# Page loading for the decode batches unrolled, with the next batch's first key pages loaded earlier, and the gate copies moved within the attention steps

A Trainium2 kernel in raw Bass, reviewed for correctness before it was run.

## The reference

~~~python
import jax, jax.numpy as jnp
from jax import lax
import numpy as np
D_MODEL = 1024
BATCH = 1
SEQ = 512
DEPTH = 1
DEC_BATCH = 8
DEC_SEQ = 4
PAST_LEN = 1024
PAGE_SIZE = 128
HEAD_DIM = 64
FOX_HEADS = 8
DSW_HEADS = 8
FOX_W = FOX_HEADS * HEAD_DIM
DSW_W = DSW_HEADS * HEAD_DIM
DSW_WINDOWS = (128, 512, 2048)
DSW_DILATIONS = (1, 4, 16)
DSW_TAPS = DSW_WINDOWS[0] // DSW_DILATIONS[0] + 1
DSW_MAX_WINDOW = max(DSW_WINDOWS)
FFN_HIDDEN = ((8 * D_MODEL + 3 * 256 - 1) // (3 * 256)) * 256
Q_BLOCK = 128
ROPE_THETA = 10000.0
RMS_EPS = 1e-6
SCALE = HEAD_DIM ** -0.5
FORGET_BIAS_BASE = 2.0
IN_SIZES = (FOX_W, FOX_W, FOX_W, FOX_HEADS, DSW_W, DSW_W, DSW_W, D_MODEL, D_MODEL)
IN_COLS = sum(IN_SIZES)
kernel_name = "fox_dilated_window_hybrid_step"
def rmsnorm(x, g):
    xf = x.astype(jnp.float32)
    y = xf * lax.rsqrt(jnp.mean(xf * xf, axis=-1, keepdims=True) + RMS_EPS)
    return (y * g.astype(jnp.float32)).astype(x.dtype)
def rope(x, pos):
    half = HEAD_DIM // 2
    inv = ROPE_THETA ** (-jnp.arange(half, dtype=jnp.float32) / half)
    ang = pos.astype(jnp.float32)[:, None] * inv[None, :]
    cos = jnp.cos(ang)[None, :, None, :]
    sin = jnp.sin(ang)[None, :, None, :]
    xf = x.astype(jnp.float32)
    x1, x2 = xf[..., :half], xf[..., half:]
    return jnp.concatenate([x1 * cos - x2 * sin, x2 * cos + x1 * sin], axis=-1).astype(x.dtype)
def project(x, pos, norm1_g, w_in, b_f, qn_f, kn_f, qn_d, kn_d):
    B, T, _ = x.shape
    z = rmsnorm(x, norm1_g) @ w_in
    splits = [int(v) for v in np.cumsum(IN_SIZES)[:-1]]
    qf, kf, vf, ff, qd, kd, vd, ga, gb = jnp.split(z, splits, axis=-1)
    qf = rmsnorm(qf.reshape(B, T, FOX_HEADS, HEAD_DIM), qn_f)
    kf = rmsnorm(kf.reshape(B, T, FOX_HEADS, HEAD_DIM), kn_f)
    vf = vf.reshape(B, T, FOX_HEADS, HEAD_DIM)
    logf = jax.nn.log_sigmoid((ff + b_f).astype(jnp.float32))
    qd = rope(rmsnorm(qd.reshape(B, T, DSW_HEADS, HEAD_DIM), qn_d), pos)
    kd = rope(rmsnorm(kd.reshape(B, T, DSW_HEADS, HEAD_DIM), kn_d), pos)
    vd = vd.reshape(B, T, DSW_HEADS, HEAD_DIM)
    return qf, kf, vf, logf, qd, kd, vd, ga, gb
def fox_prompt(q, k, v, logf):
    B, S, H, hd = q.shape
    nb = S // Q_BLOCK
    c = jnp.cumsum(logf, axis=1)
    cT = c.swapaxes(1, 2)
    qb = q.reshape(B, nb, Q_BLOCK, H, hd).swapaxes(0, 1)
    cb = cT.reshape(B, H, nb, Q_BLOCK).transpose(2, 0, 1, 3)
    kpos = jnp.arange(S)
    def block(args):
        i, qi, ci = args
        s = jnp.einsum('bqhd,bkhd->bhqk', qi, k).astype(jnp.float32) * SCALE
        s = s + ci[..., None] - cT[:, :, None, :]
        qpos = i * Q_BLOCK + jnp.arange(Q_BLOCK)
        s = jnp.where(kpos[None, :] <= qpos[:, None], s, -jnp.inf)
        p = jax.nn.softmax(s, axis=-1)
        return jnp.einsum('bhqk,bkhd->bqhd', p.astype(v.dtype), v)
    out = lax.map(block, (jnp.arange(nb), qb, cb))
    return out.swapaxes(0, 1).reshape(B, S, H, hd)
def fox_sample(q, k_new, v_new, lf_new, pool_k, pool_v, pool_lf, page_table):
    DB, T, H, hd = q.shape
    kp = pool_k[page_table].reshape(DB, -1, H, hd)
    vp = pool_v[page_table].reshape(DB, -1, H, hd)
    lp = pool_lf[page_table].reshape(DB, -1, H).astype(jnp.float32)
    P = kp.shape[1]
    k_all = jnp.concatenate([kp, k_new.astype(kp.dtype)], axis=1)
    v_all = jnp.concatenate([vp, v_new.astype(vp.dtype)], axis=1)
    c = jnp.cumsum(jnp.concatenate([lp, lf_new], axis=1), axis=1).swapaxes(1, 2)
    s = jnp.einsum('bqhd,bkhd->bhqk', q, k_all).astype(jnp.float32) * SCALE
    s = s + c[:, :, P:, None] - c[:, :, None, :]
    mask = jnp.arange(P + T)[None, :] <= (P + jnp.arange(T))[:, None]
    s = jnp.where(mask, s, -jnp.inf)
    p = jax.nn.softmax(s, axis=-1)
    return jnp.einsum('bhqk,bkhd->bqhd', p.astype(v_all.dtype), v_all)
def dsw_distances():
    return np.arange(DSW_TAPS)[None, :] * np.array(DSW_DILATIONS)[:, None]
def dilated_attend(q, kb, vb, idx, valid):
    kg = kb[:, idx]
    vg = vb[:, idx]
    s = jnp.einsum('bqhd,bgqnhd->bhgqn', q, kg).astype(jnp.float32) * SCALE
    s = jnp.where(valid[None, None], s, -jnp.inf)
    lse = jax.nn.logsumexp(s, axis=-1, keepdims=True)
    p = jnp.exp(s - lse)
    o = jnp.einsum('bhgqn,bgqnhd->bhgqd', p.astype(vb.dtype), vg)
    w = jax.nn.softmax(lse, axis=2)[..., 0]
    return jnp.einsum('bhgq,bhgqd->bqhd', w.astype(o.dtype), o)
def dsw_prompt(q, k, v):
    B, S, H, hd = q.shape
    nb = S // Q_BLOCK
    dist = dsw_distances()
    r = np.arange(Q_BLOCK)
    idx = jnp.asarray(DSW_MAX_WINDOW + r[None, :, None] - dist[:, None, :], jnp.int32)
    rel = jnp.asarray(r[None, :, None] - dist[:, None, :], jnp.int32)
    pad = ((0, 0), (DSW_MAX_WINDOW, 0), (0, 0), (0, 0))
    kp = jnp.pad(k, pad)
    vp = jnp.pad(v, pad)
    qb = q.reshape(B, nb, Q_BLOCK, H, hd).swapaxes(0, 1)
    def block(args):
        i, qi = args
        start = i * Q_BLOCK
        kband = lax.dynamic_slice_in_dim(kp, start, DSW_MAX_WINDOW + Q_BLOCK, axis=1)
        vband = lax.dynamic_slice_in_dim(vp, start, DSW_MAX_WINDOW + Q_BLOCK, axis=1)
        valid = (start + rel) >= 0
        return dilated_attend(qi, kband, vband, idx, valid)
    out = lax.map(block, (jnp.arange(nb), qb))
    return out.swapaxes(0, 1).reshape(B, S, H, hd)
def dsw_sample(q, k_new, v_new, buf_k, buf_v):
    L = buf_k.shape[1]
    T = q.shape[1]
    kb = jnp.concatenate([buf_k, k_new.astype(buf_k.dtype)], axis=1)
    vb = jnp.concatenate([buf_v, v_new.astype(buf_v.dtype)], axis=1)
    raw = L + np.arange(T)[None, :, None] - dsw_distances()[:, None, :]
    valid = jnp.asarray(raw >= 0)
    idx = jnp.asarray(np.maximum(raw, 0), jnp.int32)
    out = dilated_attend(q, kb, vb, idx, valid)
    return out, kb[:, -L:], vb[:, -L:]
def merge_ffn(x, of, od, ga, gb, w_o_fox, w_o_dsw, w_out, norm2_g, w_gate, w_up, w_down):
    B, T, _ = x.shape
    m = (jax.nn.sigmoid(ga) * (of.reshape(B, T, FOX_W) @ w_o_fox)
         + jax.nn.sigmoid(gb) * (od.reshape(B, T, DSW_W) @ w_o_dsw))
    h = x + m @ w_out
    u = rmsnorm(h, norm2_g)
    return h + (jax.nn.silu(u @ w_gate) * (u @ w_up)) @ w_down
def setup_inputs(seed: int = 0) -> dict:
    key = jax.random.key(seed)
    ks = iter(jax.random.split(key, 32))
    f32 = jnp.float32
    def nrm(shape, scale=1.0):
        return scale * jax.random.normal(next(ks), shape, f32)
    n_pages = PAST_LEN // PAGE_SIZE
    n_phys = (5 * DEC_BATCH * n_pages + 3) // 4
    win = min(DSW_MAX_WINDOW, PAST_LEN)
    inp = {}
    inp["x_prompt"] = nrm((BATCH, SEQ, D_MODEL))
    inp["x_sample"] = nrm((DEC_BATCH, DEC_SEQ, D_MODEL))
    inp["cache_k_fox"] = nrm((DEPTH, n_phys, PAGE_SIZE, FOX_HEADS, HEAD_DIM))
    inp["cache_v_fox"] = nrm((DEPTH, n_phys, PAGE_SIZE, FOX_HEADS, HEAD_DIM))
    inp["cache_logf_fox"] = jax.nn.log_sigmoid(
        FORGET_BIAS_BASE + 2.0 * jax.random.uniform(next(ks), (DEPTH, n_phys, PAGE_SIZE, FOX_HEADS), f32)
        + nrm((DEPTH, n_phys, PAGE_SIZE, FOX_HEADS), 0.5))
    inp["state_k_dsw"] = nrm((DEPTH, DEC_BATCH, win, DSW_HEADS, HEAD_DIM))
    inp["state_v_dsw"] = nrm((DEPTH, DEC_BATCH, win, DSW_HEADS, HEAD_DIM))
    inp["page_table"] = jax.random.permutation(next(ks), n_phys)[:DEC_BATCH * n_pages].reshape(
        DEC_BATCH, n_pages).astype(jnp.int32)
    inp["norm1_g"] = 1.0 + nrm((DEPTH, D_MODEL), 0.02)
    inp["w_in"] = nrm((DEPTH, D_MODEL, IN_COLS), D_MODEL ** -0.5)
    inp["b_f"] = FORGET_BIAS_BASE + 2.0 * jax.random.uniform(next(ks), (DEPTH, FOX_HEADS), f32)
    inp["q_norm_fox"] = 1.0 + nrm((DEPTH, HEAD_DIM), 0.02)
    inp["k_norm_fox"] = 1.0 + nrm((DEPTH, HEAD_DIM), 0.02)
    inp["q_norm_dsw"] = 1.0 + nrm((DEPTH, HEAD_DIM), 0.02)
    inp["k_norm_dsw"] = 1.0 + nrm((DEPTH, HEAD_DIM), 0.02)
    inp["w_o_fox"] = nrm((DEPTH, FOX_W, D_MODEL), FOX_W ** -0.5)
    inp["w_o_dsw"] = nrm((DEPTH, DSW_W, D_MODEL), DSW_W ** -0.5)
    inp["w_out"] = nrm((DEPTH, D_MODEL, D_MODEL), D_MODEL ** -0.5)
    inp["norm2_g"] = 1.0 + nrm((DEPTH, D_MODEL), 0.02)
    inp["w_gate"] = nrm((DEPTH, D_MODEL, FFN_HIDDEN), D_MODEL ** -0.5)
    inp["w_up"] = nrm((DEPTH, D_MODEL, FFN_HIDDEN), D_MODEL ** -0.5)
    inp["w_down"] = nrm((DEPTH, FFN_HIDDEN, D_MODEL), FFN_HIDDEN ** -0.5)
    return inp
def reference(x_prompt, x_sample, cache_k_fox, cache_v_fox, cache_logf_fox, state_k_dsw, state_v_dsw,
              page_table, norm1_g, w_in, b_f, q_norm_fox, k_norm_fox, q_norm_dsw, k_norm_dsw,
              w_o_fox, w_o_dsw, w_out, norm2_g, w_gate, w_up, w_down):
    S = x_prompt.shape[1]
    T = x_sample.shape[1]
    P = page_table.shape[1] * cache_k_fox.shape[2]
    Lp = min(DSW_MAX_WINDOW, S)
    pos_p = jnp.arange(S)
    pos_s = P + jnp.arange(T)
    hp, hs = x_prompt, x_sample
    kfp, vfp, lfp, kdp, vdp = [], [], [], [], []
    kfs, vfs, lfs, kds, vds = [], [], [], [], []
    for l in range(DEPTH):
        pw = (norm1_g[l], w_in[l], b_f[l], q_norm_fox[l], k_norm_fox[l], q_norm_dsw[l], k_norm_dsw[l])
        ow = (w_o_fox[l], w_o_dsw[l], w_out[l], norm2_g[l], w_gate[l], w_up[l], w_down[l])
        qf, kf, vf, lf, qd, kd, vd, ga, gb = project(hp, pos_p, *pw)
        of = fox_prompt(qf, kf, vf, lf)
        od = dsw_prompt(qd, kd, vd)
        kfp.append(kf); vfp.append(vf); lfp.append(lf)
        kdp.append(kd[:, S - Lp:]); vdp.append(vd[:, S - Lp:])
        hp = merge_ffn(hp, of, od, ga, gb, *ow)
        qf, kf, vf, lf, qd, kd, vd, ga, gb = project(hs, pos_s, *pw)
        of = fox_sample(qf, kf, vf, lf, cache_k_fox[l], cache_v_fox[l], cache_logf_fox[l], page_table)
        od, nbk, nbv = dsw_sample(qd, kd, vd, state_k_dsw[l], state_v_dsw[l])
        kfs.append(kf); vfs.append(vf); lfs.append(lf)
        kds.append(nbk); vds.append(nbv)
        hs = merge_ffn(hs, of, od, ga, gb, *ow)
    return (hp, hs,
            jnp.stack(kfp), jnp.stack(vfp), jnp.stack(lfp), jnp.stack(kdp), jnp.stack(vdp),
            jnp.stack(kfs), jnp.stack(vfs), jnp.stack(lfs), jnp.stack(kds), jnp.stack(vds))
_drawn_inputs = setup_inputs
def setup_inputs(seed=0):
    import zlib
    import numpy as np
    out = dict(_drawn_inputs(seed))
    spreads = {}
    factors = {'cache_logf_fox': 3.939,
     'norm1_g': 2.825,
     'q_norm_fox': 8.0,
     'k_norm_fox': 2.821,
     'q_norm_dsw': 8.0,
     'k_norm_dsw': 3.01,
     'norm2_g': 3.91}
    for name, (base, spread) in spreads.items():
        noise = np.random.default_rng([zlib.crc32(name.encode()), seed]).standard_normal(out[name].shape)
        drawn = base * np.exp(spread * noise) if base else spread * noise
        out[name] = __import__('jax').numpy.asarray(drawn.astype(out[name].dtype))
    for name, factor in factors.items():
        out[name] = (out[name] * factor).astype(out[name].dtype)
    return out
~~~

## The kernel before

This version passed the check below.

Parts that the change does not touch are left out, as marked.

~~~python
import concourse.bass as bass
from concourse import mybir
from contextlib import ExitStack
D, TP, DB, DS = 1024, 512, 8, 4
TS = DB * DS
T = TP + TS
HALF = T // 2
KT = D // 128
HD, H = 64, 8
W = H * HD
NPAIR = W // 128
FFN, KF = 2816, 22
PAST, PAGE = 1024, 128
NPG = PAST // PAGE
EPS = 1e-6
NEG = -1e30
PT_ = [128, 128, 128, 128, TS]
FOX, DSW = 0, 1
NCH = [NPG + 1, 6]
NALL = NCH[0] + NCH[1]
NKF = 3
KD = KF // 2
PASSES = ((0, 0), (0, 1), (1, 0))
COL_F, COL_G = 3 * W, 3 * W + H + 3 * W
BLOCKS = [W, 0, 3 * W + H + W, 3 * W + H, 2 * W, 3 * W + H + 2 * W]
C_ID, C_MEAN, C_ONE, C_TRI, C_NTRI, C_LC, C_COS, C_SIN, C_DM, C_FM = 0, 128, 256, 384, 512, 1408, 1920, 2240, 2560, 2584
C_END = 2588
def program(nc, x_prompt, x_sample, cache_k, cache_v, cache_lf, state_k, state_v, page_table, norm1_g, w_in, b_f,
# ... lines 29 to 31 left out
    ALU, ACT, AX = mybir.AluOpType, mybir.ActivationFunctionType, mybir.AxisListType
    ds = bass.ds
    ctx = ExitStack()
    with ctx:
        ctx.enter_context(nc.allow_non_contiguous_dma(reason="small parameter vectors"))
        names = set()
        def sem(name):
            return ctx.enter_context(nc.semaphore(name))
        ARENA = 53184
# ... lines 41 to 76 left out
        SEL = cur[0]
# ... lines 78 to 109 left out
        Z = cur[0]
        rows = put([4, 5, W], Z)
        xrow = put([5, D], Z)
        WQ = put([2, 4, W], Z + 10240)
# ... lines 114 to 127 left out
        AT = put([2, NPAIR, T], Z + 16896)
        kT = put([2 * NPAIR, T], Z + 21248)
        negc = put([H, TP], Z + 12544)
        PP = [put([2, TP], Z + at) for at in (2048, 3072, 33024)]
        PTs = put([2, 2, TP], Z + 30976)
        K0 = put([NPG, W], Z + 12544)
        WR = put([4, 1024], Z)
        WS = put_r("w_split", [2, 2, 1024], Z + 4096)
# ... lines 136 to 155 left out
        WSD = put_r("wd_split", [2, 2, KD * 128], Z)
        yT = put([2, T], X2at)
        yst = put([2, 5, 128], X2at + 1088)
        bank = [ctx.enter_context(nc.psum_tensor(f"bank{i}", [128, 512], f32)) for i in range(8)]
        def key_slot(ch):
            return ch % NKF if ch < NCH[0] else NKF + ch - NCH[0]
        def key_rows(ch):
            n = key_slot(ch)
            return Kr[:, n, :] if n < 5 else Kx[:, n - 5, :]
        TB = (0, 1, 3)
        TO = (0, 1, 4, 2, 3)
        GP = 7
        HALF_STEPS = [0]
        for e in (2, 3, 3, 2, 3, 3, 2, 3, 3, 2, 3, 3):
            HALF_STEPS.append(HALF_STEPS[-1] + e)
        NST = 32
        def at_step(n):
            return n // 4, 3 - n % 4
        def half_at(t):
            return max(e for e in range(2 * GP - 2) if HALF_STEPS[e] <= t)
        def gate_share(t):
# ... lines 177 to 221 left out
        k_in = [sem(f"keys_in{s}") for s in range(NKF + NCH[1])]
        w_in_ = [sem(f"w_in{s}") for s in range(4)]
        wh_ok, wl_ok, prod_ps, g_ok = sem("w_hi"), sem("w_lo"), sem("product_halves"), sem("gate_copied")
        cc_ps, cc_ok = sem("sc_in_psum"), sem("sc_ready")
        kt_ps, kt_a, kt_v, ktq = sem("skT_psum"), sem("skT_act"), sem("skT_dve"), sem("skT_used")
        sc_ps, s1_ok, mp_ok, mt_ps, m_col, dg_ok, mb_ps, sub_ok, sp_ok, sum_ok, so_ps, ri_ok, on_ok, ot_ps, sat_ok = [sem("sa_" + n) for n in (
            "scores", "biased", "chunk_max", "max_T", "max", "max_diag", "max_bc", "shifted", "probs", "sums", "outputs", "recip", "rows", "rows_T", "outT")]
        cpy = sem("state_copied")
        gr_ok, ub_ok = sem("ffn_gate_normed"), sem("ffn_up_normed")
# ... lines 231 to 237 left out
        N_PARAM = 7
        SP_PAGES = 24
        block = ctx.enter_context(nc.Block())
        @block.sync
        def _(sp):
# ... lines 243 to 245 left out
                sp.dma_start(xrow[:, t, :], xp_v[:, t, :]).then_inc(x_in[t], 16)
            def shift(b):
                sp.dma_start(kds_v[b, 0:PAST - DS], sk_v[b, DS:PAST]).then_inc(cpy, 16)
                sp.dma_start(vds_v[b, 0:PAST - DS], sv_v[b, DS:PAST]).then_inc(cpy, 16)
            for n in range(12):
                blk, kh = n // 2, n % 2
                if n >= 2:
                    sp.wait_ge(wql_ok, n - 1)
                    sp.wait_ge(z_ps, 5 * (n - 2) + 3)
                sp.dma_start(WQ[:, n % 2], win_v[:, 4 * kh:4 * kh + 4, BLOCKS[blk]:BLOCKS[blk] + W]).then_inc(wq_in[n % 2], 16)
                if n == 1:
                    sp.dma_start(cp[:, C_MEAN:C_END], cpack[:, C_MEAN:C_END]).then_inc(c_in, 16)
                    sp.dma_start(wf, win_v[:, :, COL_F:COL_F + H]).then_inc(f_in, 16)
                if n % 2 and n >= 3:
                    shift(blk - 1)
                if n == 2:
                    sp.wait_ge(p_in, 16 * N_PARAM)
                if 2 <= n < 8:
                    for r in range(4 * n - 8, 4 * n - 4):
                        pg = sp.value_load(ptab[0:1, r:r + 1], min_val=0, max_val=n_phys - 1)
                        sp.dma_start(lfraw[r:r + 1], cl_v[ds(pg, 1)]).then_inc(l_in, 16)
                if n == 10:
                    sp.wait_ge(lt_ps, 1)
                    sp.wait_ge(p_in, 16 * N_PARAM)
                    sp.dma_start(W0.rearrange("p (k n) -> p k n", n=128), win_v[:, :, COL_G:COL_G + 128]).then_inc(w_in_[0], 32)
            sp.wait_ge(nc_st, 16)
            sp.wait_ge(wql_ok, 12)
            for h in (4, 6, 0, 2):
                if h == 0:
                    sp.wait_ge(z_ps, 5 * 11 + 3)
                sp.dma_start(negc[:, h:h + 2], negc_rows[h:h + 2].rearrange("(a h) t -> a h t", a=1).to_broadcast([128, 2, TP])).then_inc(nc_in, 16)
            ring = lambda s: WR[:, s].rearrange("p (k n) -> p k n", n=128)
            sp.wait_ge(tr_ps, 4)
            sp.wait_ge(st_k, 16 * 4)
            page0 = [sp.value_load(ptab[0:1, n:n + 1], min_val=0, max_val=n_phys - 1) for n in range(NPG)]
            for n in range(1, GP + 1):
                if n >= 3:
                    sp.wait_ge(wl_ok, n - 1)
                sp.dma_start(ring(n % 2), win_v[:, :, COL_G + n * 128:COL_G + (n + 1) * 128]).then_inc(w_in_[n % 2], 32)
            sp.wait_ge(s_mx, 2 * 16)
            for ch in range(NPG):
                sp.dma_start(K0[:, ch], ck_v[ds(page0[ch], 1)].rearrange("a g n -> (a g) n")).then_inc(k0_in, 16)
            sp.wait_ge(sts, 16 * 3)
            sp.wait_ge(st_v, 16 * 2)
            sp.wait_ge(at_ok, 32)
            def pages(b, s, first):
                page = page0 if first else [sp.value_load(ptab[0:1, ds(b * NPG + n, 1)], min_val=0, max_val=n_phys - 1) for n in range(NPG)]
                sp.wait_ge(wl_ok, GP + b)
                sp.dma_start(ring(s), win_v[:, :, ds(COL_G + (GP + 1) * 128 + b * 128, 128)]).then_inc(w_in_[s], 32)
                def keys(ch, src, rows=128):
                    sp.dma_start(key_rows(ch)[0:rows], src).then_inc(k_in[key_slot(ch)], 16)
                for ch in range(NCH[0]):
                    if first and ch < NPG:
                        continue
                    if not first:
                        sp.wait_ge(kt_ps, b * NALL + (ch - NKF + 1 if ch >= NKF else ch - 8))
                    if ch < NPG:
                        keys(ch, ck_v[ds(page[ch], 1)].rearrange("a g n -> (a g) n"))
                    else:
                        keys(ch, kfs_v[ds(b, 1)].rearrange("a g n -> (a g) n"), DS)
                for n in range(4):
                    if not first:
                        sp.wait_ge(kt_ps, b * NALL - NCH[1] + n + 1)
                    keys(NCH[0] + n, sk_v[ds(b, 1), 512 + 128 * n:640 + 128 * n].rearrange("a g n -> (a g) n"))
                if not first:
                    sp.wait_ge(kt_ps, b * NALL)
                else:
                    sp.wait_ge(z_init, 9)
                keys(NALL - 1, kds_v[ds(b, 1), PAST - DS:PAST].rearrange("a g n -> (a g) n"), DS)
                keys(NALL - 2, sk_v[ds(b, 1), 0:512].rearrange("a (g r) n -> (a g) r n", r=16)[:, 0:4, :])
                if not first:
                    sp.wait_ge(so_ps, 2 * b - 1)
                for n in range(NPG):
                    sp.dma_start(Vf[:, n, :], cv_v[ds(page[n], 1)].rearrange("a g n -> (a g) n")).then_inc(vf_in, 16)
                sp.dma_start(Vf[0:DS, NPG, :], vfs_v[ds(b, 1)].rearrange("a g n -> (a g) n")).then_inc(vf_in, 16)
                if not first:
                    sp.wait_ge(so_ps, 2 * b)
                for n in range(4):
                    sp.dma_start(Vd[:, n, :], sv_v[ds(b, 1), 512 + 128 * n:640 + 128 * n].rearrange("a g n -> (a g) n")).then_inc(vd_in, 16)
                sp.dma_start(Vd[:, 4, :], sv_v[ds(b, 1), 0:512].rearrange("a (g r) n -> (a g) r n", r=16)[:, 0:4, :]).then_inc(vd_in, 16)
                sp.dma_start(Vd[0:DS, 5, :], vds_v[ds(b, 1), PAST - DS:PAST].rearrange("a g n -> (a g) n")).then_inc(vd_in, 16)
            pages(0, 0, True)
            with sp.Fori(0, (DB - 2) // 2) as i:
                for s in (1, 0):
                    pages(2 * i + 2 - s, s, False)
            pages(DB - 1, 1, False)
            for m in range(8):
                if m < 2:
                    sp.wait_ge(wl_ok, 16 + m - 1)
                elif m < 4:
                    sp.wait_ge(kt_ps, DB * NALL)
                else:
                    sp.wait_ge(wl_ok, 16 + m - 3)
                for k in range(2):
                    sp.dma_start(ring(m % 4)[:, 4 * k:4 * k + 4], wof_v[k][:, :, m * 128:(m + 1) * 128]).then_inc(w_in_[m % 4], 16)
            for m in range(8):
                if m == 4:
                    sp.wait_ge(sat_ok, 4 * DB)
                    for kh in range(2):
                        sp.dma_start(WDr[:, kh], wd_v[:, KD * kh:KD * kh + KD, 0:128]).then_inc(wd_in[kh], 16)
                sp.wait_ge(wl_ok, 24 + m - 3)
                sp.dma_start(ring(m % 4), wx_v[:, :, m * 128:(m + 1) * 128]).then_inc(w_in_[m % 4], 32)
            with sp.Fori(0, KF // 2) as i:
                for s in range(4):
                    sp.wait_ge(wl_ok, 32 + 4 * i + s - 3)
                    sp.dma_start(ring(s), wg_v[s % 2][:, :, ds((2 * i + s // 2) * 128, 128)]).then_inc(w_in_[s], 32)
            for n in range(2, 16):
                m, kh = n // 2, n % 2
                sp.wait_ge(dl_ok, n - 1)
                sp.dma_start(WDr[:, kh], wd_v[:, KD * kh:KD * kh + KD, m * 128:(m + 1) * 128]).then_inc(wd_in[kh], 16)
            sp.wait_ge(cpy, 16 * 2 * DB)
            sp.wait_ge(st_k, 16 * 4)
            sp.wait_ge(st_v, 16 * 2)
            sp.wait_ge(st_lf, 16)
            sp.wait_ge(sts, 16 * 3)
        @block.gpsimd
        def _(pool):
            nc.gpsimd.memset(epsc, EPS).then_inc(eps_ok, 1)
            nc.gpsimd.memset(Qs, 0.0).then_inc(z_init, 1)
            nc.gpsimd.memset(lfx, 0.0).then_inc(z_init, 1)
            nc.gpsimd.memset(ssum, 1.0).then_inc(z_init, 1)
            nc.gpsimd.memset(mp, 0.0).then_inc(z_init, 1)
            nc.gpsimd.memset(lfall[:, NPG], 0.0).then_inc(z_init, 1)
            nc.gpsimd.memset(ssq, 1.0).then_inc(pad_ok, 1)
            nc.gpsimd.memset(X2f[:, 2 * KT * T:].bitcast(f32), 0.0).then_inc(pad_ok, 1)
            nc.gpsimd.memset(fT[0:8], 0.0).then_inc(pad_ok, 1)
            for n, g in enumerate((kn_f, qn_f, kn_d, qn_d)):
                pool.dma_start(gains[:, n, :], g[0:1, :].to_broadcast([128, HD])).then_inc(p_in, 16)
            pool.dma_start(bf, b_f[0:1, :].to_broadcast([128, H])).then_inc(p_in, 16)
            pool.dma_start(ptab[0:1, :], page_table.rearrange("b n -> (b n)").rearrange("(a n) -> a n", a=1)).then_inc(p_in, 16)
            pool.dma_start(g2, norm2_g[0].rearrange("(k p) -> p k", p=128)).then_inc(p_in, 16)
            pool.wait_ge(p_in, 16 * N_PARAM)
            for r in range(SP_PAGES, DB * NPG):
                pg = pool.value_load(ptab[0:1, r:r + 1], min_val=0, max_val=n_phys - 1)
                pool.dma_start(lfraw[r:r + 1], cl_v[ds(pg, 1)]).then_inc(lg_in, 16)
            pool.wait_ge(lf_ok, 3)
            pool.dma_start(lf_p[0, 0].rearrange("(t p) h -> p t h", p=128), lfx[:, 0:4, :]).then_inc(st_lf, 16)
            pool.dma_start(lfs_v.rearrange("b s h -> (b s) h"), lfx[0:TS, 4, :]).then_inc(sts, 16)
            pool.wait_ge(sts, 16)
            pool.wait_ge(z_init, 5)
            pool.dma_start(lfall[0:DS, NPG], lfs_v.rearrange("b s h -> s b h")).then_inc(ln_in, 16)
            for blk, out_p, out_s in ((0, kfp_v, kfs_v), (2, kdp_v, kds_v)):
                pool.wait_ge(row_ok, 5 * blk + 5)
                pool.dma_start(out_p, rows[:, blk, 0:4, :]).then_inc(st_k, 16)
                if blk == 0:
                    pool.dma_start(out_s.rearrange("b s n -> (b s) n"), rows[0:TS, blk, 4, :]).then_inc(st_k, 16)
                else:
                    pool.dma_start(out_s[:, PAST - DS:PAST, :], rows[0:TS, blk, 4, :]).then_inc(st_k, 16)
            for k, out_p, out_s in ((0, vfp_v, vfs_v), (1, vdp_v, vds_v)):
                pool.wait_ge(z_used, 5 * (4 + k) + 5)
                pool.dma_start(out_p, vrows[:, 0:4, k * W:(k + 1) * W]).then_inc(st_v, 16)
                if k == 0:
                    pool.dma_start(out_s.rearrange("b s n -> (b s) n"), vrows[0:TS, 4, k * W:(k + 1) * W]).then_inc(sts, 16)
                else:
                    pool.dma_start(out_s[:, PAST - DS:PAST, :], vrows[0:TS, 4, k * W:(k + 1) * W]).then_inc(sts, 16)
            pool.wait_ge(tr_a, 8)
            pool.wait_ge(tr_v, 8)
            pool.wait_ge(z_init, 3)
            for k in range(2):
                for j in range(2):
                    nc.gpsimd.tensor_copy(Qs[64 * j:64 * j + 64, k, :, :, j, :],
                                          qT[64 * j:64 * j + 64, 4 * k:4 * k + 4, TP:T].rearrange("p c (b q) -> p b c q", q=DS)).then_inc(Qs_ok, 1)
            pool.wait_ge(Qs_ok, 4)
            pool.wait_ge(c_in, 16)
# ... lines 410 to 419 left out
            pool.wait_ge(sts, 16 * 3)
            nc.gpsimd.memset(key_rows(NALL - 1), 0.0).then_inc(z_init, 1)
            nc.gpsimd.memset(Vf[:, NPG, :], 0.0).then_inc(z_init, 1)
            nc.gpsimd.memset(Vd[:, 5, :], 0.0).then_inc(z_init, 1)
            nc.gpsimd.memset(ps_, 1.0).then_inc(z_init, 1)
            pool.wait_ge(rb_ok, 2)
# ... lines 426 to 429 left out
        def _(act):
            def stds(used, ok, dst):
                act.wait_ge(used, KT)
                for hf in range(2):
                    nc.scalar.activation(dst[:, hf * HALF:(hf + 1) * HALF], bank[6 + hf][:, 0:HALF], ACT.Sqrt, bias=epsc).then_inc(ok, 1)
            def hi(dst, src, whole, n, done):
                act.wait_ge(whole, n)
                nc.scalar.copy(dst, src).then_inc(done, 1)
            def wq_hi(n):
                act.wait_ge(wq_in[n % 2], 16 * (n // 2) + 16)
# ... lines 440 to 444 left out
            for n, t in enumerate((4, 0, 1, 2, 3)):
                P = PT_[t]
# ... lines 447 to 479 left out
            def unproject(dst, t):
                P = PT_[t]
# ... lines 482 to 487 left out
            def rows_block(blk):
                wq_hi(2 * blk + 2)
                for n, t in enumerate(TO):
                    P = PT_[t]
                    act.wait_ge(z_ps, 10 * blk + 5 + n + 1)
                    unproject(lambda c: rows[0:P, blk, t, c], t)
                    act.wait_ge(z_used, 5 * blk + n + 1)
                    if 5 * blk + n >= 2:
                        act.wait_ge(zs_sum, 5 * blk + n - 1)
                    nc.scalar.activation(sq[0:P, n % 2, 0:W], rows[0:P, blk, t, :], ACT.Square).then_inc(zs_ok, 1)
                wq_hi(2 * blk + 3)
                act.wait_ge(zs_sum, 5 * blk + 5)
                nc.scalar.activation(ssum[:, blk], ssum[:, blk], ACT.Sqrt, bias=epsc, scale=1.0 / HD).then_inc(zs_std, 1)
            def logf_sums():
                act.wait_ge(cT_ps, 1)
                nc.scalar.copy(negcT[0:8], bank[6][0:8, :]).then_inc(cT_sb, 1)
                act.wait_ge(cc_ps, 1)
                nc.scalar.copy(cneg[:, 0:NPG].rearrange("p c b h -> p (c b h)"), bank[5][:, :]).then_inc(cc_ok, 1)
                nc.scalar.copy(cneg[:, NPG].rearrange("p b h -> p (b h)"), bank[7][:, 0:64]).then_inc(cc_ok, 1)
                act.wait_ge(cT_sb, 1)
                act.dma_start(negc_rows, negcT[0:8]).then_inc(nc_st, 16)
            def w_hi(c, s, first=False, gates=False):
                if isinstance(c, int) and c < 16 or gates:
                    act.wait_ge(w_in_[s], 16 * (c - s) + 32)
                else:
                    act.wait_ge(w_in_[s], 8 * (c - s) - 128 + (256 if s < 2 else 0) + 32)
                if not first:
                    act.wait_ge(prod_ps, 2 * c - 2)
                if first:
                    nc.scalar.copy(WS0[:, 0], W0).then_inc(wh_ok, 1)
                else:
                    nc.scalar.copy(WS[:, s % 2, 0], WR[:, s]).then_inc(wh_ok, 1)
            act.wait_ge(z_init, 3)
            for blk in range(4):
                rows_block(blk)
                if blk == 0:
                    rstd_rows()
                if blk == 2:
                    forget_exp()
            for k in range(2):
                if k == 0:
                    wq_hi(10)
                for n, t in enumerate(TO):
                    P = PT_[t]
                    act.wait_ge(z_ps, 10 * (4 + k) + 5 + n + 1)
                    unproject(lambda c: vrows[0:P, t, k * W + c.start:k * W + c.stop], t)
                if k == 0:
                    wq_hi(11)
                    logf_sums()
                    w_hi(0, 0, True)
            for u in range(0, 16, 2):
                blk, c = u // 4, u % 4
                dst = (kT, qT)[blk % 2][:, 4 * (blk // 2) + c]
                sc = 1.0 if blk % 2 == 0 else HD ** -0.5
                act.wait_ge(tr_ps, u + 1)
                b0 = 2 * (u % 3)
                nc.scalar.activation(dst[:, 0:TP], bank[b0][:, :], ACT.Copy, scale=sc)
                nc.scalar.activation(dst[:, TP:T], bank[b0 + 1][:, 0:TS], ACT.Copy, scale=sc).then_inc(tr_a, 1)
            def gate(n, hf, e):
                act.wait_ge(prod_ps, 2 * n + hf + 1)
                act.wait_ge(c_in, 16)
                nc.scalar.copy(zg[:, ds(n, 1), hf * HALF:(hf + 1) * HALF].rearrange("p a n -> p (a n)"),
                               bank[e][:, 0:HALF]).then_inc(g_ok, 1)
            def gate_parts(t):
                e = half_at(t)
                if t and half_at(t - 1) != e:
                    gate(1 + (e - 1) // 2, (e - 1) % 2, 7)
                for n in range(2, GP + 1):
                    if t == HALF_STEPS[2 * n - 4] + 1:
                        w_hi(n, n % 2)
            def step(n):
                if n < NST:
                    gate_parts(n)
                    N = 128 * (at_step(n)[1] + 1)
                    act.wait_ge(s_nm, n + 1)
                    for j in range(2):
                        e = 2 * (n % 2) + j
                        nc.scalar.activation(PP[n % 3][:, j, 0:N], PP[n % 3][:, j, 0:N], ACT.Exp, bias=negm[:, e], accum_out=rs[:, e]).then_inc(p_ok, 1)
                    if n in COPIES:
                        e, b = COPIES.index(n) % 2, 5 + COPIES.index(n) // 2
                        act.dma_start((kds_v, vds_v)[e][b, 0:PAST - DS], (sk_v, sv_v)[e][b, DS:PAST]).then_inc(cpy, 16)
                if 2 <= n < NST + 2:
                    m = n - 2
                    N = 128 * (at_step(m)[1] + 1)
                    act.wait_ge(pt_ps, 2 * m + 1)
                    nc.scalar.copy(PTs[:, m % 2, 0, 0:N], bank[4][:, 0:N]).then_inc(pt_a, 1)
                if n >= 3:
                    m = n - 3
                    p, i = at_step(m)
                    act.wait_ge(o_ps, m + 1)
                    nc.scalar.copy(AT[:, p // 4, p % 4, i * 128:(i + 1) * 128], bank[6][:, i * 128:(i + 1) * 128]).then_inc(at_ok, 1)
            COPIES = (1, 6, 11, 16, 20, 24)
            act.wait_ge(st_k, 16 * 4)
            w_hi(1, 1)
            gate(0, 0, 6)
            gate(0, 1, 7)
            for n in range(NST + 3):
                step(n)
                if n == NST - 1:
                    gate(GP - 1, 1, 7)
            act.wait_ge(st_v, 16 * 2)
            act.wait_ge(sts, 16 * 3)
            def keysT(b, ch):
                act.wait_ge(kt_ps, b * NALL + ch + 1)
                nc.scalar.copy(KTs[:, ch % 3], bank[TB[ch % 3]][:, :]).then_inc(kt_a, 1)
            def batch(b, s, last=False):
                def keys_next(*chs):
                    for ch in chs:
                        if not last:
                            keysT(b + 1, ch)
                w_hi(GP + 2 + b, 1 - s, gates=True)
                keys_next(0, 2)
                act.wait_ge(sub_ok, 2 * b + 2)
                nc.scalar.activation(S1, S1, ACT.Exp).then_inc(sp_ok, 1)
                keys_next(4)
                gate(GP + 1 + b, 0, 6)
                keys_next(6, 8, 10, 12, 14)
                gate(GP + 1 + b, 1, 7)
            gate(GP, 0, 7)
            for ch in range(0, NALL, 2):
                keysT(0, ch)
                if ch == 4:
                    w_hi(GP + 1, 0)
            gate(GP, 1, 6)
            batch(0, 0)
            with act.Fori(0, (DB - 2) // 2) as i:
                for s in (1, 0):
                    batch(2 * i + 2 - s, s)
            batch(DB - 1, 1, last=True)
            for k in range(2 * NPAIR):
                hi(Ahl[:, 0, k], AT[:, k // NPAIR, k % NPAIR], sat_ok, 4 * DB, ah_ok)
                if k == 5:
                    w_hi(17, 1)
            for m in range(8):
                act.wait_ge(zn_ok, m + 9)
                nc.scalar.activation(zg[:, m:m + 9:8, :], zg[:, m:m + 9:8, :], ACT.Sigmoid).then_inc(sg_ok, 1)
            for m in range(8):
                w_hi(18 + m, (18 + m) % 4)
                hi(M2[:, 0, m], tmpM[:, m % 2], mt_ok, m + 1, mh_ok)
            for m in range(8):
                w_hi(26 + m, (26 + m) % 4)
                act.wait_ge(h_ok, m + 1)
                nc.scalar.activation(X2[:, 0, m], xT[:, m], ACT.Copy, scale=g2[:, m:m + 1]).then_inc(uh_ok, 1)
                if m >= 2:
                    act.wait_ge(sq2_used, m - 1)
                nc.scalar.activation(sq2[:, m % 2], xT[:, m], ACT.Square).then_inc(sq2_ok, 1)
            stds(sq2_used, std2_ok, std2)
            def d_hi(n):
# ... lines 636 to 643 left out
                nc.scalar.copy(WSD[:, s, 0], WDr[:, s].rearrange("p k n -> p (k n)")).then_inc(dh_ok, 1)
            def silu(m, s, first=False, last=False):
                c = 32 + 2 * m
                act.wait_ge(gr_ok, m + 1)
                nc.scalar.activation(sg[:, s], gr[:, s], ACT.Sigmoid).then_inc(sil_ok, 1)
                if last:
                    d_hi(0)
                elif not first:
                    w_hi(c + 2, (2 * s + 2) % 4)
                act.wait_ge(ht_ok, m + 1)
                act.wait_ge(c_in, 16)
                nc.scalar.copy(Hhl[:, 0, ds(m, 1)].rearrange("p a n -> p (a n)"), tmpH).then_inc(hh_ok, 1)
                if not last:
                    w_hi(c + 3, (2 * s + 3) % 4)
# ... lines 658 to 666 left out
            def yrows(m, s, warm):
# ... lines 668 to 672 left out
                act.wait_ge(yst_ok, m + 1)
                act.dma_start(yp_v[:, :, ds(m * 128, 128)], yst[:, s, 0:4, :]).then_inc(y_st[s], 16)
                act.dma_start(ys_v[:, ds(m * 128, 128)], yst[0:TS, s, 4, :]).then_inc(y_st[s], 16)
            for m in range(8):
                for n in (2 * m + 2, 2 * m + 3):
# ... lines 678 to 685 left out
        def _(dve):
            V = nc.vector
# ... lines 688 to 710 left out
            def forget_bias():
                dve.wait_ge(f_ps, 1)
                for t in range(5):
                    P = PT_[t]
# ... lines 715 to 722 left out
            def page_sums():
                dve.wait_ge(lt_ps, 1)
                V.tensor_copy(lfall[:, 0:NPG].rearrange("p c b h -> p h b c"),
                              bank[6][:, :].rearrange("p (h b c) -> p h b c", h=H, b=DB)).then_inc(lp_ok, 1)
                dve.wait_ge(lp_ok, 1)
                V.tensor_copy(lfc[:, 0], lfall[:, 0]).then_inc(lp_ok, 1)
# ... lines 729 to 734 left out
            def norm_block(blk, rope, i0):
                wq_lo(2 * blk + 2)
                for n, t in enumerate(TO):
                    P = PT_[t]
# ... lines 739 to 745 left out
                for t in range(5):
                    P = PT_[t]
# ... lines 748 to 792 left out
            def step(n):
                if 1 <= n <= NST:
# ... lines 795 to 798 left out
                    N = 128 * (at_step(m)[1] + 1)
                    for j in range(2):
                        V.tensor_scalar(PP[m % 3][:, j, 0:N], PP[m % 3][:, j, 0:N], rinv[:, 2 * (m % 2) + j], None, ALU.mult).then_inc(pn_ok, 1)
                if n < NST:
                    p, i = at_step(n)
                    N = 128 * (i + 1)
# ... lines 805 to 818 left out
                if 2 <= n < NST + 2:
                    m = n - 2
                    N = 128 * (at_step(m)[1] + 1)
# ... lines 822 to 833 left out
            def keysT(b, ch):
                dve.wait_ge(kt_ps, b * NALL + ch + 1)
                V.tensor_copy(KTs[:, ch % 3], bank[TB[ch % 3]][:, :]).then_inc(kt_v, 1)
            def batch(b, s, last=False):
                def keys_next(*chs):
                    for ch in chs:
# ... lines 840 to 842 left out
                sc = hq(bank[2][:, 0:NALL * 32].rearrange("p (c n) -> p c n", n=32))
                V.tensor_tensor(hq(S1)[:, part[0]], sc[:, part[0]], cneg[:, :, ds(b, 1)].rearrange("p c e h -> p c h e").to_broadcast([128, NCH[0], H, DS]), ALU.add).then_inc(s1_ok, 1)
                V.tensor_tensor(hq(S1)[:, part[1]], sc[:, part[1]], dmask.rearrange("p c (e q) -> p c e q", e=1).to_broadcast([128, NCH[1], H, DS]), ALU.add).then_inc(s1_ok, 1)
                dve.wait_ge(s1_ok, 3 * b + 1)
                V.tensor_tensor(hq(S1)[:, NPG], hq(S1)[:, NPG], fmask.rearrange("p (a q) -> p a q", a=1).to_broadcast([128, H, DS]), ALU.add).then_inc(s1_ok, 1)
                dve.wait_ge(s1_ok, 3 * b + 3)
                for k in range(2):
# ... lines 850 to 856 left out
                for k in range(2):
                    V.tensor_tensor(S1[:, part[k]], S1[:, part[k]], bank[5][:, 32 * k:32 * k + 32].rearrange("p (a n) -> p a n", a=1).to_broadcast([128, NCH[k], 32]), ALU.subtract).then_inc(sub_ok, 1)
                keys_next(3)
                dve.wait_ge(sp_ok, b + 1)
# ... lines 861 to 872 left out
                for k in range(2):
                    for j in range(2):
                        V.tensor_copy(AT[64 * j:64 * j + 64, k, :, ds(TP + b * DS, DS)], own(k, j)).then_inc(sat_ok, 1)
                keys_next(9)
                keys_next(11, 13)
# ... lines 878 to 891 left out
            for m in range(8):
                c0, b0 = 16 + m, 4 * (m % 2)
                dve.wait_ge(prod_ps, 2 * c0 + 2)
                dve.wait_ge(sg_ok, m + 1)
                if m >= 1:
# ... lines 897 to 922 left out
            dve.wait_ge(rstd2_ok, 1)
            def hidden(m, s, first=False, last=False):
                b0, c0 = 4 * s, 32 + 2 * m
                dve.wait_ge(prod_ps, 2 * c0 + 2)
                for hf in range(2):
                    c = slice(hf * HALF, (hf + 1) * HALF)
# ... lines 929 to 935 left out
                V.tensor_tensor(gr[:, s], gr[:, s], sg[:, s], ALU.mult).then_inc(gm_ok, 1)
                dve.wait_ge(prod_ps, 2 * c0 + 4)
                for hf in range(2):
                    c = slice(hf * HALF, (hf + 1) * HALF)
# ... lines 940 to 945 left out
                V.tensor_tensor(Hhl[:, 1, ds(m, 1)].rearrange("p a n -> p (a n)"), tmpH,
                                Hhl[:, 0, ds(m, 1)].rearrange("p a n -> p (a n)").bitcast(f32), ALU.subtract).then_inc(hid_ok, 1)
                dve.wait_ge(hid_ok, m + 1)
                if not last:
# ... lines 950 to 971 left out
        def _(pe):
            mm = nc.tensor.matmul
            def halves(banks, w, src, ks, done, first=True, last=True):
                for hf in range(2):
                    for n, (a, b) in enumerate(PASSES):
# ... lines 977 to 1027 left out
            for t in range(4):
                mm(bank[6][:, t * 128:(t + 1) * 128], ones, dgx[:, t, :], start=True, stop=True)
            mm(bank[7][:, 0:TS], ones[0:TS], dgx[0:TS, 4, 0:TS], start=True, stop=True).then_inc(rb_ps, 1)
            pe.wait_ge(wfg_ok, 1)
            for k in range(KT):
# ... lines 1033 to 1043 left out
            pe.wait_ge(l_in, 16 * SP_PAGES)
            pe.wait_ge(lg_in, 16 * (DB * NPG - SP_PAGES))
            for h in range(H):
                i = nc.tensor.transpose(bank[6][:, h * 64:(h + 1) * 64], lfraw[0:64].rearrange("p g h -> p h g")[:, h], ident[0:64, 0:64])
            i.then_inc(lt_ps, 1)
            qkv(4, False)
            def page_prefix():
                pe.wait_ge(lp_ok, NPG + 1)
                pe.wait_ge(ln_in, 16)
                flat = lambda a: a.rearrange("p c b h -> p (c b h)")
                mm(bank[5][:, :], ntri[:, 384:512], flat(lfall[:, 0:NPG]), start=True, stop=False)
                mm(bank[5][:, 64:512], ntri[:, 768:896], flat(lfc[:, 0:NPG - 1]), start=False, stop=True)
                mm(bank[7][:, 0:64], ntri[:, 384:512], flat(lfall[:, NPG:]), start=True, stop=False)
                mm(bank[7][:, 0:64], ntri[:, 768:896], flat(lfc[:, NPG - 1:]), start=False, stop=True).then_inc(cc_ps, 1)
            pe.wait_ge(lp_ok, 1)
            pe.wait_ge(lf_ok, 3)
# ... lines 1060 to 1074 left out
            for u in range(16):
# ... lines 1076 to 1083 left out
                for t in range(4):
                    nc.tensor.transpose(bank[b0][:, t * 128:(t + 1) * 128], rows[:, blk, t, c * 128:(c + 1) * 128], ident)
                nc.tensor.transpose(bank[b0 + 1][:, 0:TS], rows[0:TS, blk, 4, c * 128:(c + 1) * 128], ident[0:TS, 0:TS]).then_inc(tr_ps, 1)
                gate0(16 + 2 * u, 18 + 2 * u)
            pe.wait_ge(tr_a, 8)
            pe.wait_ge(tr_v, 8)
            def gate(s, m, e):
                hf, p, k = m // 24, m // 8 % 3, m % 8
                a, b = PASSES[p]
# ... lines 1093 to 1103 left out
            def gates(n, s, m0, m1):
                for m in range(m0, m1):
                    if m == 0:
                        pe.wait_ge(wl_ok, n + 1)
                    if m % 24 == 0:
                        pe.wait_ge(g_ok, 2 * n + m // 24 - (0 if m == 0 and isinstance(n, int) else 1))
                    gate(s, m, 6 + m // 24)
            def scores_of(n):
# ... lines 1112 to 1139 left out
            for n in range(NST + 3):
# ... lines 1141 to 1143 left out
                else:
                    for m in range(8 * (n - NST), 8 * (n - NST) + 8):
                        if m == 0:
                            pe.wait_ge(wl_ok, GP + 1)
                            pe.wait_ge(g_ok, 2 * GP)
                        gate(GP % 2, m, 7)
                if 2 <= n < NST + 2:
# ... lines 1151 to 1155 left out
            def keys_T(b, ch, first):
# ... lines 1157 to 1163 left out
                if first and ch < NPG:
                    pe.wait_ge(k0_in, 16 * NPG)
                    rows_ = K0[:, ch]
                else:
                    loads = b if ch >= NCH[0] else 0 if first else 3 * b - 3 + ch // NKF + (1 if ch % NKF == 2 else 0)
                    pe.wait_ge(k_in[key_slot(ch)], 16 * loads + 16)
                    rows_ = key_rows(ch)
                for c in range(NPAIR):
                    x = nc.tensor.transpose(bank[TB[ch % 3]][:, c * 128:(c + 1) * 128], rows_[:, c * 128:(c + 1) * 128], ident)
                x.then_inc(kt_ps, 1)
            def scores(b, ch):
                pe.wait_ge(kt_v if ch % 2 else kt_a, (7 if ch % 2 else 8) * b + ch // 2 + 1)
# ... lines 1176 to 1180 left out
            def outputs(b, first):
# ... lines 1182 to 1186 left out
                for k in range(2):
                    pe.wait_ge((vf_in, vd_in)[k], 16 * NCH[k] * (b + 1))
                    for ch in range(NCH[k]):
                        for c in range(NPAIR):
                            x = mm(bank[4][32 * c:32 * c + 8, 128 * k:128 * k + 128], S1[:, ch + k * NCH[0], 8 * c:8 * c + 8],
                                   (Vf, Vd)[k][:, ch, 128 * c:128 * c + 128], start=(ch == 0), stop=(ch == NCH[k] - 1))
                    x.then_inc(so_ps, 1)
            def batch(b, s, first=False, last=False):
                g = GP + 1 + b
                if not last:
# ... lines 1197 to 1202 left out
                pe.wait_ge(dg_ok, b + 1)
                mm(bank[5][:, 0:64], ones[0:64], dg[0:64], start=True, stop=True).then_inc(mb_ps, 1)
                for ch in range(NALL):
                    if not last and ch + 2 < NALL:
# ... lines 1207 to 1235 left out
            batch(DB - 1, 1, last=True)
            pe.wait_ge(sat_ok, 4 * DB)
            pe.wait_ge(g_ok, 4 * DB)
            def merged(m, s, first):
                pe.wait_ge(wl_ok, 16 + m + 1)
# ... lines 1241 to 1337 left out
_INS = ["x_prompt", "x_sample", "cache_k_fox", "cache_v_fox", "cache_logf_fox", "state_k_dsw", "state_v_dsw", "page_table",
# ... lines 1339 to 1370 left out
def kernel(**inputs):
# ... lines 1372 to 1376 left out
    for name, a in [(n, inputs[n]) for n in _INS] + [("cpack", constants())]:
        a = np.ascontiguousarray(a)
        arrays["in_" + name] = a
        args.append(nc.dram_tensor("in_" + name, a.shape, mybir.dt.from_np(a.dtype), kind="ExternalInput").ap())
    args.append(nc.dram_tensor("negc_rows", (H, TP), mybir.dt.float32, kind="Internal").ap())
    L = 1
    outs = [(1, TP, D), (DB, DS, D), (L, 1, TP, H, HD), (L, 1, TP, H, HD), (L, 1, TP, H), (L, 1, TP, H, HD), (L, 1, TP, H, HD),
            (L, DB, DS, H, HD), (L, DB, DS, H, HD), (L, DB, DS, H), (L, DB, PAST, H, HD), (L, DB, PAST, H, HD)]
    for i, shape in enumerate(outs):
        args.append(nc.dram_tensor(f"out_{i}", shape, mybir.dt.float32, kind="ExternalOutput").ap())
# ... lines 1387 to 1390 left out
~~~

## The change

The sync engine's per-batch loading is written as a plain Python loop over the eight decode batches. The first three key pages of batch b+1 can then be issued before the value pages of batch b, so that the key transposes of the next batch find their rows already there. On the scalar engine, each finished half of a gate product is copied out of bank 7 at the end of the step that completes it, right after that step's exponentials, instead of at the start of the next step. The tensor engine should then wait less before it starts the next half.

~~~diff
--- before.py
+++ after.py
@@ -287,49 +287,52 @@
                 sp.dma_start(K0[:, ch], ck_v[ds(page0[ch], 1)].rearrange("a g n -> (a g) n")).then_inc(k0_in, 16)
             sp.wait_ge(sts, 16 * 3)
             sp.wait_ge(st_v, 16 * 2)
             sp.wait_ge(at_ok, 32)
-            def pages(b, s, first):
-                page = page0 if first else [sp.value_load(ptab[0:1, ds(b * NPG + n, 1)], min_val=0, max_val=n_phys - 1) for n in range(NPG)]
+            def page_regs(b):
+                return [sp.value_load(ptab[0:1, b * NPG + n:b * NPG + n + 1], min_val=0, max_val=n_phys - 1) for n in range(NPG)]
+            def page_of(a, r):
+                return a[ds(r, 1)].rearrange("a g n -> (a g) n")
+            def key(ch, src, rows=128):
+                sp.dma_start(key_rows(ch)[0:rows], src).then_inc(k_in[key_slot(ch)], 16)
+            def fox_keys(b, page, c0, c1):
+                for ch in range(c0, c1):
+                    if b:
+                        sp.wait_ge(kt_ps, b * NALL + (ch - NKF + 1 if ch >= NKF else ch - 8))
+                    key(ch, page_of(ck_v, page[ch]))
+            page = page0
+            for b in range(DB):
                 sp.wait_ge(wl_ok, GP + b)
-                sp.dma_start(ring(s), win_v[:, :, ds(COL_G + (GP + 1) * 128 + b * 128, 128)]).then_inc(w_in_[s], 32)
-                def keys(ch, src, rows=128):
-                    sp.dma_start(key_rows(ch)[0:rows], src).then_inc(k_in[key_slot(ch)], 16)
-                for ch in range(NCH[0]):
-                    if first and ch < NPG:
-                        continue
-                    if not first:
-                        sp.wait_ge(kt_ps, b * NALL + (ch - NKF + 1 if ch >= NKF else ch - 8))
-                    if ch < NPG:
-                        keys(ch, ck_v[ds(page[ch], 1)].rearrange("a g n -> (a g) n"))
-                    else:
-                        keys(ch, kfs_v[ds(b, 1)].rearrange("a g n -> (a g) n"), DS)
+                sp.dma_start(ring(b % 2), win_v[:, :, COL_G + (GP + 1 + b) * 128:COL_G + (GP + 2 + b) * 128]).then_inc(w_in_[b % 2], 32)
+                if b:
+                    fox_keys(b, page, NKF, NPG)
+                    sp.wait_ge(kt_ps, b * NALL + NPG - NKF + 1)
+                key(NPG, kfs_v[b], DS)
                 for n in range(4):
-                    if not first:
+                    if b:
                         sp.wait_ge(kt_ps, b * NALL - NCH[1] + n + 1)
-                    keys(NCH[0] + n, sk_v[ds(b, 1), 512 + 128 * n:640 + 128 * n].rearrange("a g n -> (a g) n"))
-                if not first:
+                    key(NCH[0] + n, sk_v[b, 512 + 128 * n:640 + 128 * n])
+                if b:
                     sp.wait_ge(kt_ps, b * NALL)
                 else:
                     sp.wait_ge(z_init, 9)
-                keys(NALL - 1, kds_v[ds(b, 1), PAST - DS:PAST].rearrange("a g n -> (a g) n"), DS)
-                keys(NALL - 2, sk_v[ds(b, 1), 0:512].rearrange("a (g r) n -> (a g) r n", r=16)[:, 0:4, :])
-                if not first:
+                key(NALL - 1, kds_v[b, PAST - DS:PAST], DS)
+                key(NALL - 2, sk_v[b, 0:512].rearrange("(g r) n -> g r n", r=16)[:, 0:4, :])
+                if b < DB - 1:
+                    following = page_regs(b + 1)
+                    fox_keys(b + 1, following, 0, NKF)
+                if b:
                     sp.wait_ge(so_ps, 2 * b - 1)
                 for n in range(NPG):
-                    sp.dma_start(Vf[:, n, :], cv_v[ds(page[n], 1)].rearrange("a g n -> (a g) n")).then_inc(vf_in, 16)
-                sp.dma_start(Vf[0:DS, NPG, :], vfs_v[ds(b, 1)].rearrange("a g n -> (a g) n")).then_inc(vf_in, 16)
-                if not first:
+                    sp.dma_start(Vf[:, n, :], page_of(cv_v, page[n])).then_inc(vf_in, 16)
+                sp.dma_start(Vf[0:DS, NPG, :], vfs_v[b]).then_inc(vf_in, 16)
+                if b:
                     sp.wait_ge(so_ps, 2 * b)
                 for n in range(4):
-                    sp.dma_start(Vd[:, n, :], sv_v[ds(b, 1), 512 + 128 * n:640 + 128 * n].rearrange("a g n -> (a g) n")).then_inc(vd_in, 16)
-                sp.dma_start(Vd[:, 4, :], sv_v[ds(b, 1), 0:512].rearrange("a (g r) n -> (a g) r n", r=16)[:, 0:4, :]).then_inc(vd_in, 16)
-                sp.dma_start(Vd[0:DS, 5, :], vds_v[ds(b, 1), PAST - DS:PAST].rearrange("a g n -> (a g) n")).then_inc(vd_in, 16)
-            pages(0, 0, True)
-            with sp.Fori(0, (DB - 2) // 2) as i:
-                for s in (1, 0):
-                    pages(2 * i + 2 - s, s, False)
-            pages(DB - 1, 1, False)
+                    sp.dma_start(Vd[:, n, :], sv_v[b, 512 + 128 * n:640 + 128 * n]).then_inc(vd_in, 16)
+                sp.dma_start(Vd[:, 4, :], sv_v[b, 0:512].rearrange("(g r) n -> g r n", r=16)[:, 0:4, :]).then_inc(vd_in, 16)
+                sp.dma_start(Vd[0:DS, 5, :], vds_v[b, PAST - DS:PAST]).then_inc(vd_in, 16)
+                page = following
             for m in range(8):
                 if m < 2:
                     sp.wait_ge(wl_ok, 16 + m - 1)
                 elif m < 4:
@@ -549,10 +552,8 @@
                 nc.scalar.copy(zg[:, ds(n, 1), hf * HALF:(hf + 1) * HALF].rearrange("p a n -> p (a n)"),
                                bank[e][:, 0:HALF]).then_inc(g_ok, 1)
             def gate_parts(t):
                 e = half_at(t)
-                if t and half_at(t - 1) != e:
-                    gate(1 + (e - 1) // 2, (e - 1) % 2, 7)
                 for n in range(2, GP + 1):
                     if t == HALF_STEPS[2 * n - 4] + 1:
                         w_hi(n, n % 2)
             def step(n):
@@ -562,8 +563,11 @@
                     act.wait_ge(s_nm, n + 1)
                     for j in range(2):
                         e = 2 * (n % 2) + j
                         nc.scalar.activation(PP[n % 3][:, j, 0:N], PP[n % 3][:, j, 0:N], ACT.Exp, bias=negm[:, e], accum_out=rs[:, e]).then_inc(p_ok, 1)
+                    if n == NST - 1 or half_at(n + 1) != half_at(n):
+                        e = half_at(n)
+                        gate(1 + e // 2, e % 2, 7)
                     if n in COPIES:
                         e, b = COPIES.index(n) % 2, 5 + COPIES.index(n) // 2
                         act.dma_start((kds_v, vds_v)[e][b, 0:PAST - DS], (sk_v, sv_v)[e][b, DS:PAST]).then_inc(cpy, 16)
                 if 2 <= n < NST + 2:
@@ -582,10 +586,8 @@
             gate(0, 0, 6)
             gate(0, 1, 7)
             for n in range(NST + 3):
                 step(n)
-                if n == NST - 1:
-                    gate(GP - 1, 1, 7)
             act.wait_ge(st_v, 16 * 2)
             act.wait_ge(sts, 16 * 3)
             def keysT(b, ch):
                 act.wait_ge(kt_ps, b * NALL + ch + 1)
~~~

## The check

The check is the build for the chip, then a run in the instruction-level simulator with its race detector on. The run must end, and the outputs must be finite and agree with the reference within bounds. The ways it can end:

A. it passes
B. a data race: two accesses to the same memory (SBUF, PSUM or DRAM) that nothing orders, a PSUM bank conflict among them
C. a semaphore race: a wait that different increments can meet, or an increment or clear that is not ordered with a wait and can change what the wait sees
D. deadlock or hang: instructions wait on each other for ever, whether the build finds the cycle, the simulator stops, or the run times out
E. NaN or inf turns up in an output or on the way
F. wrong values: finite, but they differ from the reference by more than the check allows
G. a read of memory that was never written or still holds another tile's data, or an access out of bounds
H. the build refuses the kernel: no space, an operand or instruction that the hardware rules do not allow, or a check of the builder such as low-precision accumulation
I. the chip stops the program with an error

## The review, before the run

**Key slots 0 to 2 (sync engine writes, PE reads).** This is the riskiest part, because three loads move ahead of other waits. `fox_keys(b + 1, following, 0, NKF)` waits `kt_ps >= 15(b+1) + ch - 8`, which is 15b+7, 15b+8 and 15b+9. The last users of the three slots are chunks 6, 7 and 8 of batch b, whose transposes bring `kt_ps` to exactly those values. For chunks 3 to 7 the wait is 15b + ch - 2, the transpose of chunk ch-3. `key(NPG, ...)` waits 15b+6, which is chunk 5. All are right.

**`k_in` counts.** PE waits for `16 * loads + 16` with `loads = 3b - 3 + ch // 3`, plus one for slot 2.
- Batch 1 chunk 0 is the first load of slot 0 and needs 16.
- Batch 1 chunk 2 is the second load of slot 2, after batch 0's chunk 8, and needs 32. Chunk 8 needs 64.
- Batch 2 chunk 0 is the fourth load of slot 0 and needs 64.

The order per slot has not changed. A new load on a slot always follows the transpose that waited for the old one, so no two increments compete for a wait.

**The dropped wait.** Formerly batch 1's chunks 0 to 2 came after `wl_ok >= 8`. Now they come before it. They still wait `kt_ps >= 7`, and PE passed `pe.wait_ge(wl_ok, GP + 1)` in its step loop before any key transpose, so that order holds transitively. `at_ok >= 32` and `z_init >= 9` still precede.

**Deadlock on the sync queue.** The values of batch b, for b below 7, now follow a wait for `kt_ps >= 15b + 9`. Those transposes run in PE's batch b-1, or before batch 0. They need key loads issued in iteration b or earlier, and no values later than those issued in iteration b-1. The gate weights of iteration b are issued first in that iteration. Nothing PE needs to reach that count lies behind the wait.

**Values.** `so_ps >= 2b - 1` and `2b` still guard `Vf` and `Vd`, and there are still nine and six loads per batch. `page` holds batch b while `following` holds b+1, and the swap comes last. In the last iteration the stale `following` is never used.

**Indices.** `ring(b % 2)` equals the old `s` in every trip. The weight columns are `COL_G + (GP + 1 + b) * 128` as before. `sk_v[b, 0:512].rearrange("(g r) n -> g r n", r=16)[:, 0:4, :]` has the old shape [32, 4, 512]. Integer indexing of `sk_v`, `sv_v`, `kds_v` and `vds_v` already occurs in `shift`.

**Registers.** Unrolling gives 56 page-number loads in the loop where there were 24, with about 16 live at once. The old loop also carried an index and register-valued waits. A build limit here cannot be ruled out from the visible text.

**Gate copies.** `HALF_STEPS` is 0, 2, 5, 8, ..., 29, 32. The new condition is true at steps 1, 4, 7, ..., 28, 31, which is twelve times, once for each e from 0 to 11, in the old order. `g_ok` and `prod_ps` counts therefore match: half e waits `prod_ps >= e + 3`, and the last is `gate(6, 1, 7)` at 14. The removed `gate(GP - 1, 1, 7)` is that one.

**Deadlock on the scalar queue.** This place deserves the least trust, since PE's step body is partly hidden. The copy now blocks before the scalar engine's `pt_a` for step n-2 and `at_ok` for step n-3. PE must finish the gate share of step n without them. In the visible branch, gate products precede `if 2 <= n < NST + 2:`. The scalar engine's lag of three for `o_ps` and the two `PTs` buffers imply that PE's output in step n needs `pt_a` and `at_ok` from no later scalar step than n-1. No cycle follows. `w_hi(n)` keeps its place, and its wait `prod_ps >= 2n - 2` refers to halves finished earlier.

**Bank 7.** PE refills it only after `g_ok`, and the reader waits on `prod_ps`. An earlier copy narrows the interval and adds no second user. `zg` is read much later. The arithmetic is unchanged.

Chances: A 86%, B 2%, C 1%, D 4%, E 0.5%, F 1%, G 1%, H 4%, I 0.5%.

Forecast: A

## The result

The version passed the check. It also gave the right result on a Trainium2 chip.

## Which parts matter

Each of these was run through the same check:

- the change without its part at lines 553 to 554 (from `if t and half_at(t - 1) != e:`) of the kernel before: failed with a data race ("RaceCondition: Single-core race (core 0) / WRITE(buffer54_106) without proper synchronization with prior op WRITE(buffer54_106) which is Activation instruction #144, but this WRITE is only synchronized with Activation instructions through #141. / Prior Instruction I-2839 : ACT TensorCopy wait:S[consts_in]>=16 out=[dt.float32@buffer54_106_set+544:[[8704, 128], [1, 272]]] in=[dt.float32@bank7_set:[[512, 128], [1, 272]]]  update:S[gate_copied]++1")

## Why

**Gate copies.** `HALF_STEPS` begins 0, 2, 5, 8, 10 and ends 26, 29, 32. The new condition `if n == NST - 1 or half_at(n + 1) != half_at(n):` holds at steps 1, 4, 7, 9, 12, 15, 17, 20, 23, 25, 28 and 31. That is one `gate(1 + e // 2, e % 2, 7)` for each e from 0 to 11, in the old order. Inside `gate`, the wait `prod_ps >= 2 * n + hf + 1` becomes e + 3, so the copy follows the half that it reads. `g_ok` still rises by one per half, which is what PE's waits count before it refills bank 7.

The new copy and the removal of the old one belong together, and the run with a part left out shows it. With the two lines from `if t and half_at(t - 1) != e:` still present, e = 0 is copied at step 1 by the new line and at step 2 by the old one.

Both copies are `gate(1, 0, 7)`, and both write `zg` from element 544 for 272 elements. That is n = 1, first half, the range named in the message. The detector reported a second write as unordered with the first. The message does not name that write's engine; by the code it is the copy at step 2. Both run on the scalar engine, and nothing waits between them for the first to finish.

In that variant `g_ok` would also count such a half twice, which could let PE refill bank 7 too soon. The run stopped at the write race, so this effect was not seen.

The clause `n == NST - 1` is also needed. `half_at(32)` and `half_at(31)` are both 11, because `half_at` looks only at e below 12. Without the clause, e = 11 would get no copy and `g_ok` would stay one short (not run). It takes the place of the removed `gate(GP - 1, 1, 7)`.

**Early key loads.** `fox_keys(b + 1, following, 0, NKF)` waits for `kt_ps` of 15b + 7, 15b + 8 and 15b + 9. These are the transposes of chunks 6, 7 and 8 of batch b, the latest chunks assigned to slots 0, 1 and 2. The formula `ch - 8` is unchanged, but it is now called with b + 1. Passing b would have waited 15 transposes too few and let the load overwrite rows still to be read (not run).

The order of loads per slot is as before, so PE's `loads` formula still fits. Batch 1 chunk 2 is the second load of slot 2 and needs 32. Batch 2 chunk 0 is the fourth load of slot 0 and needs 64.

**Page numbers.** The values of batch b use `page`, while the early keys use `following`, and `page = following` comes last. Swapping before the value loads would have paired batch b's probabilities with the next batch's pages (not run).

**Progress of the sync queue.** The value loads of batch b, for b below 7, now stand behind `kt_ps >= 15b + 9`. Those transposes need key rows issued earlier on that queue. They also need gate weights, because the scalar engine's `w_hi` for the gate product stands before some of its key copies; the weights of iteration b are issued first in that iteration. On the reading that PE transposes batch b during batch b - 1, they need no values later than those of batch b - 1, issued one iteration earlier. That the run ended agrees with this.

**Not settled.** PE's step body and the loop that interleaves its transposes are partly left out above. The absence of a cycle through `pt_a` and `at_ok`, behind the earlier blocking copy, is shown by the passing run and not by a full trace. No run removed the key-load part, so the need for each of its waits is argued from counts. Nothing above measures whether the version is faster.

## On a chip

The early key loads depend on each DMA having fully landed at its full count of 16. The Trainium skill, "DMA: Bandwidth & Descriptors", warns that two DMAs in flight on one semaphore can meet a wait early, and by the `kt_ps` waits in the code each `k_in` slot has only one load in flight. The version was right on a Trainium2 chip, but the number of chip runs is not stated, so rare timings remain open.

## The review in hindsight

The forecast of A was right. For the gate copies, the deciding step was counting the new condition as true "twelve times, once for each e from 0 to 11, in the old order", and matching the last one to the removed `gate(GP - 1, 1, 7)`. The run with the old lines kept shows that a second copy of the same half is refused. For the keys, the deciding step was working out 15b+7, 15b+8 and 15b+9 and the `k_in` counts.

One statement is loose: "The last users of the three slots are chunks 6, 7 and 8 of batch b" is not true of slots 0 and 1 for b = 0. There PE reads chunks 6 and 7 from `K0`, by `rows_ = K0[:, ch]`. The waits are then stricter than those two slots need as key buffers, so the conclusion stands.

The claim that no cycle arises on the scalar queue was an inference about partly hidden PE code, and the review said so.

## What to carry to other kernels

When a copy that frees a buffer is moved to another point in a loop, list the trips at which the old and the new condition fire, and check that each item is handled exactly once, the last included. A copy left in both places can be a fault even on one engine: here the race detector refused two scalar-engine writes to the same range with no wait between them. When loads are issued earlier, recompute each wait with the index of the batch being loaded, and name the last reader of the slot.
